# A change to a kernel

A Trainium2 kernel in Tile for eight cores. Each change is traced through the code before it is run; then its result is given, and at the end why.

## The inputs

From the reference program:

~~~python
D_MODEL = 2048
BATCH = 1
SEQ = 256
DEPTH = 1
N_MEM = 256
D_MIX = D_MODEL
D_CONV = 3 * D_MIX // 8
D_POOL = 3 * D_MIX // 8
D_XATT = D_MIX // 4
CONV_HEAD_DIM = 128
CONV_HEADS = D_CONV // CONV_HEAD_DIM
CONV_WIDTH = 3
POOL_WINDOWS = (2, 4, 8, 16)
POOL_GROUPS = len(POOL_WINDOWS)
POOL_GROUP_DIM = D_POOL // POOL_GROUPS
XATT_HEADS = 4
XATT_HEAD_DIM = D_XATT // XATT_HEADS
D_FF = ((8 * D_MODEL // 3 + 255) // 256) * 256
FFN_CONV_WIDTH = 3
D_IN = 3 * D_CONV + D_POOL + D_XATT
EPS = 1e-6
kernel_name = "hybrid_conv_pool_memxattn_block"
_drawn_inputs = setup_float32
def setup_float32(seed: int = 0) -> dict:
    key = jax.random.key(0)
    ks = jax.random.split(key, 18)
    f32 = jnp.float32
    nrm = lambda k, shape, scale: (jax.random.normal(k, shape, f32) * scale)
    gain = lambda k, shape: 1.0 + 0.05 * jax.random.normal(k, shape, f32)
    L = DEPTH
    return {
        "x": jax.random.normal(ks[0], (BATCH, SEQ, D_MODEL), f32),
        "mem": jax.random.normal(ks[1], (BATCH, N_MEM, D_MODEL), f32),
        "g_mix": gain(ks[2], (L, D_MODEL)),
        "g_mem": gain(ks[3], (L, D_MODEL)),
        "w_in": nrm(ks[4], (L, D_MODEL, D_IN), D_MODEL ** -0.5),
        "conv_w": nrm(ks[5], (L, CONV_WIDTH, D_CONV), CONV_WIDTH ** -0.5),
        "pool_w": nrm(ks[6], (L, POOL_GROUPS, POOL_GROUP_DIM, POOL_GROUP_DIM), POOL_GROUP_DIM ** -0.5),
        "pool_scale": gain(ks[7], (L, D_POOL)),
        "w_kv": nrm(ks[8], (L, D_MODEL, 2 * D_XATT), D_MODEL ** -0.5),
        "w_out": nrm(ks[9], (L, D_MIX, D_MODEL), D_MIX ** -0.5),
        "g_ffn": gain(ks[10], (L, D_MODEL)),
        "w_up": nrm(ks[11], (L, D_MODEL, 2 * D_FF), D_MODEL ** -0.5),
        "ffn_conv_w": nrm(ks[12], (L, FFN_CONV_WIDTH, 2 * D_FF), FFN_CONV_WIDTH ** -0.5),
        "ffn_conv_b": nrm(ks[13], (L, 2 * D_FF), 0.01),
        "w_down": nrm(ks[14], (L, D_FF, D_MODEL), D_FF ** -0.5),
        "g_final": gain(ks[15], (D_MODEL,)),
    }
def setup_float32(seed=0):
    import zlib
    import numpy as np
    out = dict(_drawn_inputs(seed))
    spreads = {}
    factors = {'g_mem': 8.0, 'ffn_conv_b': 22.53, 'pool_scale': 7.343, 'g_ffn': 4.476}
    for name, (base, spread) in spreads.items():
        noise = np.random.default_rng([zlib.crc32(name.encode()), seed]).standard_normal(out[name].shape)
        drawn = base * np.exp(spread * noise) if base else spread * noise
        out[name] = __import__('jax').numpy.asarray(drawn.astype(out[name].dtype))
    for name, factor in factors.items():
        out[name] = (out[name] * factor).astype(out[name].dtype)
    return out
def setup_inputs():
    return {k: jnp.asarray(v).astype(jnp.bfloat16) for k, v in setup_float32(0).items()}
~~~

## The kernel

This version passes the check below. Lines that stand in the diff are not repeated here, as marked.

~~~python
import math
import numpy as np
import concourse.bass as bass
from concourse import mybir
from concourse.libnrt import PhysicalAddress, logical_to_physical_core_id, get_dma_mask_from_physical
from concourse.kernels.custom_comms.operand import DstId, remote_transfer
BF = mybir.dt.bfloat16
F32 = mybir.dt.float32
ACTF = mybir.ActivationFunctionType
ALU = mybir.AluOpType
AX = mybir.AxisListType
EPS = 1e-6
S, D, NF = 256, 2048, 704
SCALE = 1.0 / math.sqrt(128.0)
WINDOWS = (2, 4, 8, 16)
def input_shard_spec():
    q = ("core_b", "hbm")
    c8 = ("core_b", "hbm", "core_a")
    r8 = ("core_a", "core_b", "hbm")
    return {
        "x": (None, None, q),
        "mem": (None, None, q),
        "w_in": (None, q, None),
        "w_kv": (None, q, None),
        "w_out": (None, None, c8),
        "w_down": (None, None, c8),
        "g_ffn": (None, c8),
        "g_final": (c8,),
        "g_mix": (None, q),
        "g_mem": (None, q),
        "conv_w": (None, None, r8),
        "pool_scale": (None, r8),
        "pool_w": (None, ("core_a", "core_b"), None, "hbm"),
    }
def _pool_consts():
    p = np.zeros((4, 256, 256), np.float32)
    for g, k in enumerate(WINDOWS):
        for t in range(256):
            lo = max(0, t - k + 1)
            p[g, lo:t + 1, t] = 1.0 / (t + 1 - lo)
            p[g, t, t] -= 1.0
    return np.concatenate([p[:, :128, :], p[:, 128:, 128:]], axis=2)
def _np_bf16(a):
    import ml_dtypes
    return a.astype(ml_dtypes.bfloat16)
def kernel(tc, ins, outs):
    nc = tc.nc
    out = outs[0]
    ident_d = nc.inline_tensor(_np_bf16(np.eye(128, dtype=np.float32)))
    pool_d = nc.inline_tensor(_np_bf16(_pool_consts()))
    SEMS = 22
    pid = nc.sync.partition_id()
    qa = pid // 4
    with tc.sbuf_pool(name="sb", bufs=1) as sb, tc.psum_pool(name="ps", bufs=7) as pp:
        def t(shape, dt=BF, name=None):
            return sb.tile(shape, dt, name=name)
        def ps(shape, dt=F32):
            return pp.tile(shape, dt, tag="ps", name="ps")
        sa_cm = tc.sbuf_pool(name="sa", bufs=1)
        sa = sa_cm.__enter__()
        def ta(shape, dt=BF, name=None):
            return sa.tile(shape, dt, name=name)
        rKV = t([128, 4, 516], name="rKV")
        rQ = t([128, 4, 134], name="rQ")
        rCC = t([128, 4, 384], name="rCC")
# ... lines 66 to 78 stand in the diff
        sCB = t([128, 4, 192], name="sCB")
        sPV = t([128, 2, 384], name="sPV")
        shared = [rKV, rQ, rCC, rCB, rPV, eATT, eCV, ePL, *eX, eSQ, *eA, *eO, *eS]
        SP = nc.sync
        gates = {}
        def gate(name, *dmas):
            gates.setdefault(name, []).extend(dmas)
        def release(name, inst):
            for d in gates.pop(name):
                tc.add_manual_dep(d.ins, inst.ins.name, mybir.DependencyInfo(
                    mybir.DependencyClass.Sync, mybir.DependencyReason.DATA), reason="gate")
        wz = t([128, 512], name="wz")
        nc.vector.memset(wz[:], 0.0)
        ident = t([128, 128], name="ident")
        nc.scalar.dma_start(out=ident[:], in_=ident_d[:, :])
        memt = ta([128, 2, 512], name="memt")
        SP.dma_start(out=memt[:], in_=ins["mem"][0].rearrange("(t p) d -> p t d", p=128))
        vG = t([8, 128], name="vG")
        vA = t([6, 128], name="vA")
        vB = t([6, 2, 4, 128], name="vB")
        nc.vector.memset(vB[:], 0.0)
        nc.vector.memset(vA[:], 0.0)
        r4 = lambda ap: ap[0].rearrange("(k p) -> k p", p=128)
        nc.scalar.dma_start(out=vG[0:4, :], in_=r4(ins["g_mem"]))
        nc.scalar.dma_start(out=vG[4:8, :], in_=r4(ins["g_mix"]))
# ... lines 104 to 121 stand in the diff
        PQ.dma_start(out=vA[5:6, 0:96], in_=ins["pool_scale"][:, :])
        pcst = t([128, 384], name="pcst")
        pcd = pool_d[:, :, :].rearrange("g p f -> p g f")
        gate("small", SP.dma_start(out=pcst[:].unsqueeze(1), in_=pcd[:, bass.ds(pid // 2, 1), :]))
        pw = t([96, 2, 96], name="pw")
# ... lines 127 to 133 stand in the diff
        ups = [(lo, hi, gv, c, a) for lo, hi in ((0, 384), (384, 704)) for gv in range(2) for c in range(2) for a in range(2)]
        def load_up(n):
            lo, hi, gv, c, a = ups[n]
            d = SP.dma_start(out=wup[c][:, 4 * a:4 * a + 4, gv * 704 + lo:gv * 704 + hi],
# ... lines 138 to 145 stand in the diff
            off = pid * 704 + gv * 5632
            SP.dma_start(out=vB[0:5, gv, 0:3, :], in_=fcw[:, bass.ds(off, 640)].rearrange("k (i p) -> i k p", p=128))
            SP.dma_start(out=vB[5:6, 0, 0:3, 64 * gv:64 * gv + 64], in_=fcw[:, bass.ds(off + 640, 64)].unsqueeze(0))
            SP.dma_start(out=vB[0:5, gv, 3, :], in_=fcb[0, bass.ds(off, 640)].rearrange("(i p) -> i p", p=128))
            SP.dma_start(out=vB[5:6, 0, 3, 64 * gv:64 * gv + 64], in_=fcb[:, bass.ds(off + 640, 64)])
        gfin = t([128, 256], name="gfin")
        SP.dma_start(out=gfin[:], in_=ins["g_final"][:].unsqueeze(0).broadcast_to([128, 256]))
# ... lines 153 to 177 stand in the diff
            sem = iter(cc.sems)
            def quad(*sends):
                sm = [next(sem) for _ in sends]
                for arm in tc.SwitchCoreId([mybir.EngineType.Pool], n=256):
                    lg, node = arm.logical % 128, arm.node_id_4
                    me_r = lg % 8
                    a, j = me_r // 4, me_r % 4
                    me = logical_to_physical_core_id(lg, node, trn_type="TRN2")
                    for s, (dst, src_of) in zip(sm, sends):
                        tr = []
                        for dj in range(4):
                            other = logical_to_physical_core_id(lg - me_r + 4 * a + dj, node, trn_type="TRN2")
                            full = get_dma_mask_from_physical(me, other)
                            mask = 0xF << (4 * dj)
                            assert full & mask == mask, (lg, node, dj, hex(full))
                            pa = PhysicalAddress.from_phys(other)
                            tr.append(remote_transfer(dst_ids=[DstId(rid=pa.rid, pnc=pa.pnc)], dma_engine_mask=mask,
                                                      remote_sem=s.sem, src=src_of(dj), dst=dst[:, j, :]))
# ... lines 196 to 220 stand in the diff
                hl = t([128, 2 * n], name=name)
                nc.vector.tensor_copy(hl[:, 0:n], src)
                nc.vector.tensor_tensor(hl[:, n:2 * n], src, hl[:, 0:n], ALU.subtract)
                return hl
            def proj(xT, w, n, tt):
                p = ps([128, n])
                for k in range(4):
                    nc.tensor.matmul(p[:], xT[:, k, tt * 128:tt * 128 + 128], w[:, k, :], start=k == 0, stop=k == 3)
                return p
            def evict(tt, o, i):
# ... lines 231 to 378 stand in the diff
            px = [ps([128, 256]) for _ in range(2)]
            cs = [slice(c * 128, c * 128 + 128) for c in range(2)]
            for c in range(2):
# ... lines 382 to 396 stand in the diff
            def ssq_send():
                pss = ps([1, 256])
                for c in range(2):
# ... lines 400 to 406 stand in the diff
            sa_cm.__exit__(None, None, None)
            sl_cm = tc.sbuf_pool(name="sl", bufs=1, reuse_waits="tile")
            sl = sl_cm.__enter__()
            pB = ps([128, 2, 4, 6], BF)
            for gv in range(2):
                for w in range(4):
                    nc.tensor.transpose(pB[:, gv, w, :], vB[:, gv, w, :], ident[0:6, 0:6])
            vecB = t([128, 2, 4, 6], F32, name="vecB")
            nc.vector.tensor_copy(vecB[:], pB[:])
            def vb(gv, w, i):
                return vecB[:, gv, w, i:i + 1]
            wmx = [t([128, 8, 128], name=f"wmx{c}") for c in range(2)]
            def up_mm(p, gv, i, c):
                for r in range(8):
                    l = wup[c][:, r, gv * 704 + i * 128:gv * 704 + i * 128 + 128] if i < 5 else wmx[c][:, r, :]
                    nc.tensor.matmul(p[:], l, eX[c][:, r, :], start=c + r == 0, stop=c + r == 8)
            gates_ = {}
            pend = []
            def head(p, gv, i):
                uu = sl.tile([128, 256], F32, name="uu", bufs=3)
                nc.vector.tensor_mul(uu[:], p[:], rsb[:])
                v = sl.tile([128, 256], F32, name="uv", bufs=6)
                nc.scalar.activation(v[:], uu[:], ACTF.Identity, bias=vb(gv, 3, i), scale=vb(gv, 2, i))
                tail()
                pend.append((uu, v, gv, i))
            def tail():
                if not pend:
                    return
                uu, v, gv, i = pend.pop()
                for w in (1, 2):
                    nc.vector.scalar_tensor_tensor(v[:, w:], uu[:, :256 - w], vb(gv, 2 - w, i), v[:, w:], ALU.mult, ALU.add)
                n = 128 if i < 5 else 64
                if gv == 0:
                    sg = sl.tile([128, 256], F32, name="sg", bufs=6)
                    nc.scalar.activation(sg[0:n, :], v[0:n, :], ACTF.Silu)
                    gates_[i] = sg
                    if i < 5:
                        return
                    vm = sl.tile([64, 256], F32, name="vmix")
                    nc.vector.tensor_copy(vm[:], v[64:128, :])
                    v = vm
                a = t([n, 256], name=f"a{i}")
# ... lines 449 to 455 stand in the diff
                        p = ps([128, 256])
                        for c in range(2):
                            up_mm(p, gv, i, c)
                        head(p, gv, i)
                    tail()
                    continue
                pg = {i: ps([128, 256]) for i in tiles}
                for c in range(2):
                    for i in tiles:
                        up_mm(pg[i], 0, i, c)
                        if c == 0 and i == 0:
                            ssq_send()
                for c in range(2):
                    for gv in range(2):
                        nc.gpsimd.tensor_copy(wmx[c][:, :, gv * 64:gv * 64 + 64], wup[c][:, :, gv * 704 + 640:gv * 704 + 704])
# ... lines 471 to 478 stand in the diff
                for i in tiles:
                    p = ps([128, 256])
# ... lines 481 to 487 stand in the diff
                    if i < 0:
                        for c in range(2):
                            l, h = max(lo, c * 128), min(hi, c * 128 + 128)
# ... lines 491 to 544 stand in the diff
~~~

## The check

Each version is built for the chip and then run in the instruction-level simulator with its race detector on. The run must end, and the outputs must be finite and agree with the reference within bounds. A version can fail by a data race, a semaphore race, a deadlock, NaN or inf, wrong values, a read of memory that it has not written, or a refusal by the build. The simulator fills memory that was never written with NaN and refuses most reads of bytes that still belong to an earlier tile. Tile gives a tile its slot at its first write; tiles of one tag take their slots in the order in which the code first writes them, while other ready work may be reordered; a deadlock over slots is found when the kernel is built. The race detector takes semaphore waits and drains, with what follows from them, as order. Queue order serves between TensorE's matmuls and transposes, except in the row-tile case below; on another engine it does not order a compute instruction's write after an earlier compute instruction's read, whatever the distance. It also counts as data races, when nothing orders them, two engines on one PSUM bank and 32-partition quadrant, reads included; two matmuls from different row tiles of one tiling mode into one bank and quadrant; and two Pool instructions in which different Q7 cores both read or both write the same 16 partitions, the cores being counted from each operand's start partition. A wait on an engine's compute instruction covers its earlier compute instructions. Most reads of SBUF or PSUM bytes last written under another tensor's name are refused, padding included.

## Change 1, to the kernel above

~~~diff
--- before.py
+++ after.py
@@ -66,13 +66,13 @@
         rCB = t([128, 4, 192], name="rCB")
         rPV = t([128, 4, 384], name="rPV")
         eATT = t([128, 8, 128], name="eATT")
-        eCV = t([96, 8, 256], name="eCV")
-        ePL = t([96, 8, 256], name="ePL")
+        eCV = t([128, 6, 256], name="eCV")
+        ePL = t([128, 6, 256], name="ePL")
         eX = [t([128, 8, 256], name=f"eX{c}") for c in range(2)]
         eSQ = t([8, 256], F32, name="eSQ")
-        eA = [t([128 if i < 5 else 64, 8, 256], name=f"eA{i}") for i in range(6)]
-        eO = [t([128, 8, n], name=f"eO{i}") for i, n in enumerate((256, 128, 128))]
-        eS = [t([128, 8, 2 * n], name=f"eS{n}") for n in (1, 2)]
+        eA = [t([128, 8 if i < 5 else 4, 256], name=f"eA{i}") for i in range(6)]
+        eO = [t([128, 8, n], name=f"eO{i}") for i, n in enumerate((256, 192, 64))]
+        eS = [t([128, 8, n], F32, name=f"eS{n}") for n in (1, 2)]
         sKV = t([128, 2, 516], name="sKV")
         sQ = t([128, 4, 134], name="sQ")
         sCC = t([128, 4, 384], name="sCC")
@@ -104,18 +104,16 @@
         wkv = ta([128, 4, 512], name="wkv")
         kvd = ins["w_kv"][0].rearrange("(k p) f -> p k f", p=128)
         SP.dma_start(out=wkv[:, :, 0:256], in_=kvd[:, :, bass.ds(qa * 256, 256)])
-        SP.dma_start(out=wkv[:, :, 256:512], in_=kvd[:, :, bass.ds(qa * 256 + 512, 256)])
         xt = ta([128, 2, 512], name="xt")
         SP.dma_start(out=xt[:], in_=ins["x"][0].rearrange("(t p) d -> p t d", p=128))
+        SP.dma_start(out=wkv[:, :, 256:512], in_=kvd[:, :, bass.ds(qa * 256 + 512, 256)])
         wind = ins["w_in"][0].rearrange("(k p) f -> p k f", p=128)
         wq = ta([128, 4, 256], name="wq")
         SP.dma_start(out=wq[:], in_=wind[:, :, bass.ds(qa * 256 + 3072, 256)])
         wcv = ta([128, 3, 4, 384], name="wcv")
         wpv = ta([128, 4, 384], name="wpv")
-        for i, off in enumerate((768, 1536, 0, 2304)):
-            d = SP.dma_start(out=wcv[:, i] if i < 3 else wpv[:], in_=wind[:, :, bass.ds(qa * 384 + off, 384)])
-            if i >= 2:
-                gate("in2", d)
+        for i, off in ((0, 768), (1, 1536), (3, 2304), (2, 0)):
+            SP.dma_start(out=wcv[:, i] if i < 3 else wpv[:], in_=wind[:, :, bass.ds(qa * 384 + off, 384)])
         PQ = nc.gpsimd
         PQ.dma_start(out=vA[0:2, :], in_=r4(ins["g_ffn"]))
         PQ.dma_start(out=vA[2:5, 0:96], in_=ins["conv_w"][0])
@@ -127,7 +125,7 @@
         gate("small", SP.dma_start(out=pw[:], in_=ins["pool_w"][0, 0].rearrange("(k p) f -> p k f", p=96)))
         xown = t([128, 2, 256], name="xown")
         gate("small", SP.dma_start(out=xown[:], in_=ins["x"][0].rearrange("(t p) d -> p t d", p=128)[:, :, bass.ds(qa * 256, 256)]))
-        wo96 = t([96, 16, 256], name="wo96")
+        wo96 = t([128, 12, 256], name="wo96")
         wo128 = t([128, 4, 256], name="wo128")
         wup = [t([128, 8, 1408], name=f"wup{c}") for c in range(2)]
         upd = ins["w_up"][0].rearrange("(j a c p) f -> c p a j f", j=4, a=2, c=2, p=128)
@@ -138,8 +136,8 @@
                              in_=upd[c, :, a, :, bass.ds(pid * 704 + gv * 5632 + lo, hi - lo)])
             gate(f"up{n}", d)
         gate("wo", SP.dma_start(out=wo128[:], in_=ins["w_out"][0, 1536:2048].rearrange("(k p) f -> p k f", p=128)))
-        for lo in (0, 8):
-            gate("wo", SP.dma_start(out=wo96[:, lo:lo + 8], in_=ins["w_out"][0, 96 * lo:96 * lo + 768].rearrange("(k p) f -> p k f", p=96)))
+        for lo in (0, 6):
+            gate("wo", SP.dma_start(out=wo96[:, lo:lo + 6], in_=ins["w_out"][0, 128 * lo:128 * lo + 768].rearrange("(q i) f -> q i f", i=6)))
         fcw = ins["ffn_conv_w"][0]
         fcb = ins["ffn_conv_b"][:, :]
         for gv in range(2):
@@ -153,25 +151,26 @@
         for n in range(16):
             load_up(n)
         wdm = t([128, 8, 5, 256], name="wdm")
-        wdt = t([64, 8, 256], name="wdt")
+        wdt = t([128, 4, 256], name="wdt")
         wdd = ins["w_down"][0].rearrange("(r k) f -> k r f", r=8)
         for i in (0, 1, 2, 5, 3, 4):
             if i < 5:
                 gate(f"down{i}", SP.dma_start(out=wdm[:, :, i, :], in_=wdd[128 * i:128 * i + 128]))
             else:
-                gate(f"down{i}", SP.dma_start(out=wdt[:], in_=wdd[640:704]))
+                for r in range(8):
+                    gate(f"down{i}", SP.dma_start(out=wdt[16 * r:16 * r + 16], in_=ins["w_down"][0, 704 * r + 640:704 * r + 704].rearrange("(p i) f -> p i f", i=4)))
         pwarm = pp.tile([128, 512], F32, tag="warm", name="warm", bufs=1)
         def warm(k):
             for _ in range(k):
                 nc.tensor.matmul(pwarm[:], wz[:, 0:128], wz[:], start=True, stop=True)
         warm(6)
         nc.scalar.preload_act_table_set("natural_log_exp_and_others")
+        ones_b = t([128, 1], name="ones_b")
+        nc.vector.memset(ones_b[:], 1.0)
         epsc = t([128, 1], F32, name="epsc")
         nc.vector.memset(epsc[:], EPS)
-        ones_b = t([128, 1], name="ones_b")
-        nc.vector.memset(ones_b[:], 1.0)
         ones8 = t([8, 128], F32, name="ones8")
-        nc.vector.memset(ones8[:], 1.0)
+        nc.vector.memset(ones8[:], 1.0 / D)
         ET = mybir.EngineType
         with tc.manual_schedule(engines={ET.PE, ET.DVE, ET.Activation, ET.Pool, ET.SP}), \
                 tc.collective(replica_groups=[list(range(8))], shared_outs=[b[:] for b in shared], sems=SEMS) as cc:
@@ -196,25 +195,30 @@
                         cc.remote_dma_fused(tr)
                 for s, (dst, _) in zip(sm, sends):
                     cc.wait_inc(s, 16, acquire=[dst[:]])
-            def allg(dst, src, pat="R p f -> S p R f"):
+            def allg(dst, src, pat="R p f -> S p R f", **sizes):
                 s = next(sem)
-                inc = cc.remote_dma_broadcast_einops(dst, src, remote_sem=s, repeat=pat)
+                inc = cc.remote_dma_broadcast_einops(dst, src, remote_sem=s, repeat=pat, sizes=sizes or None)
                 cc.wait_inc(s, inc, acquire=[dst])
             sq_junk = t([128, 512], name="sqj")
-            def prep_t(src):
-                pT = [ps([128, 2, 256], BF) for _ in range(2)]
+            def prep_t(src, nb, after0=None):
+                kb = 4 // nb
+                pT = [ps([128, kb, 256], BF) for _ in range(nb)]
                 for k in range(4):
                     for tt in range(2):
-                        nc.tensor.transpose(pT[k // 2][:, k % 2, tt * 128:tt * 128 + 128], src[:, tt, k * 128:k * 128 + 128], ident[:])
-                return pT
-            def prep_e(pT, gcol, xT):
-                for k in range(2):
-                    nc.vector.tensor_scalar_mul(xT[:, k, :], pT[0][:, k, :], vecG[:, gcol + k:gcol + k + 1])
-                    nc.scalar.activation(xT[:, 2 + k, :], pT[1][:, k, :], ACTF.Copy, scale=vecG[:, gcol + 2 + k:gcol + 3 + k])
+                        nc.tensor.transpose(pT[k // kb][:, k % kb, tt * 128:tt * 128 + 128], src[:, tt, k * 128:k * 128 + 128], ident[:])
+                    if k == 0 and after0:
+                        after0()
+                return [pT[k // kb][:, k % kb, :] for k in range(4)]
+            def prep_e(pT, gcol, xT, act):
+                for k in range(4):
+                    if k in act:
+                        nc.scalar.activation(xT[:, k, :], pT[k], ACTF.Copy, scale=vecG[:, gcol + k:gcol + k + 1])
+                    else:
+                        nc.vector.tensor_scalar_mul(xT[:, k, :], pT[k], vecG[:, gcol + k:gcol + k + 1])
             def prep_s(src, name):
                 ss = t([128, 2], F32, name=name + "ss")
                 for tt in range(2):
-                    nc.scalar.activation(sq_junk[:], src[:, tt, :], ACTF.Square, accum_out=ss[:, tt:tt + 1])
+                    nc.scalar.activation(sq_junk[:], src[:, tt, :], ACTF.Square, scale=D ** -0.5, accum_out=ss[:, tt:tt + 1])
                 return ss
             def hilo(name, src):
                 n = src.shape[1]
@@ -231,148 +235,158 @@
                 return nc.scalar.copy(o, i) if tt else nc.vector.tensor_copy(o, i)
             def rsum(o, ap):
                 nc.vector.tensor_reduce(o, ap.rearrange("p s (h n) -> p n s h", h=2), AX.XY, ALU.add)
-            def rstd(r):
-                nc.scalar.activation(r[:], r[:], ACTF.Ln, bias=epsc[:], scale=1.0 / D)
-                nc.scalar.activation(r[:], r[:], ACTF.Exp, scale=-0.5)
+            def rstd(o, ms):
+                nc.scalar.activation(o, ms, ACTF.Ln, bias=epsc[0:o.shape[0]])
+                nc.scalar.activation(o, o, ACTF.Exp, scale=-0.5)
             memT = ta([128, 4, 256], name="memT")
             xT = ta([128, 4, 256], name="xT")
-            pmT = prep_t(memt)
-            pvg = ps([128, 8], BF)
-            nc.tensor.transpose(pvg[:], vG[:], ident[0:8, 0:8])
             vecG = t([128, 8], F32, name="vecG")
-            nc.vector.tensor_copy(vecG[:], pvg[:])
-            warm(2)
-            prep_e(pmT, 0, memT)
+            def vec_g():
+                pvg = ps([128, 8], BF)
+                nc.tensor.transpose(pvg[:], vG[:], ident[0:8, 0:8])
+                nc.vector.tensor_copy(vecG[:], pvg[:])
+            def proj2(xT, w):
+                p = ps([128, 2, 256])
+                for k in range(4):
+                    for tt in range(2):
+                        nc.tensor.matmul(p[:, tt, :], xT[:, k, tt * 128:tt * 128 + 128], w[:, k, :], start=k + tt == 0, stop=k + tt == 4)
+                return p
+            def hview(ap):
+                return ap.rearrange("p h (t c) -> p h t c", t=2)
+            pmT = prep_t(memt, 4, vec_g)
+            prep_e(pmT, 0, memT, (1, 3))
             ssm = prep_s(memt, "mem")
+            p = proj2(memT, wkv[:, :, 0:256])
+            nc.vector.tensor_copy(hview(sKV[:, :, 0:256]), p[:].rearrange("p t (h c) -> p h t c", h=2))
+            pxT = prep_t(xt, 2)
+            prep_e(pxT, 4, xT, (2, 3))
+            p = proj2(memT, wkv[:, :, 256:512])
+            release("small", nc.scalar.copy(hview(sKV[:, :, 256:512]), p[:].rearrange("p t (h c) -> p h t c", h=2)))
             hlm = hilo("hlm", ssm[:])
             nc.vector.tensor_copy(sKV[:, :, 512:516], hlm[:].unsqueeze(1).broadcast_to([128, 2, 4]))
-            def kv_evict(tt, p):
-                for h in range(2):
-                    o = sKV[:, h, 0:512].rearrange("p (kv t c) -> p kv t c", kv=2, t=2)[:, :, tt, :]
-                    e = evict(tt, o, p[:].rearrange("p (kv h c) -> p kv h c", kv=2, h=2)[:, :, h, :])
-                return e
-            p = proj(memT, wkv, 512, 0)
-            pxT = prep_t(xt)
-            prep_e(pxT, 4, xT)
-            kv_evict(0, p)
-            p = proj(memT, wkv, 512, 1)
-            release("in2", kv_evict(1, p))
             ssx = prep_s(xt, "x")
-            for tt in range(2):
-                p = proj(xT, wq, 256, tt)
-                evict(0, sQ[:].rearrange("p (h t) c -> p h t c", h=2)[:, :, tt, 0:128], p[:].rearrange("p (h c) -> p h c", h=2))
+            p = proj2(xT, wq)
+            e = nc.vector.tensor_copy(sQ[:].rearrange("p (h t) c -> p h t c", h=2)[:, :, :, 0:128], p[:].rearrange("p t (h c) -> p h t c", h=2))
+            release("wo", e)
+            hlx = hilo("hlx", ssx[:])
             hlx = hilo("hlx", ssx[:])
             nc.vector.tensor_copy(sQ[:, :, 128:132], hlx[:].unsqueeze(1).broadcast_to([128, 4, 4]))
             for tt in range(2):
                 nc.vector.tensor_copy(sQ[:, tt::2, 132:134], hlx[:, tt::2].unsqueeze(1).broadcast_to([128, 2, 2]))
-            for i in range(3):
+            for i in range(4):
+                w = (wcv[:, 0], wcv[:, 1], wpv, wcv[:, 2])[i]
                 for tt in range(2):
-                    p = proj(xT, wcv[:, i], 384, tt)
-                    o = sCC[:, :, tt * 192 + i * 96:tt * 192 + i * 96 + 96] if i < 2 else sCB[:, :, tt * 96:tt * 96 + 96]
-                    e = evict(tt, o, p[:].rearrange("p (j c) -> p j c", j=4))
-                if i == 1:
-                    release("small", e)
+                    p = proj(xT, w, 384, tt)
+                    if i < 2:
+                        o = sCC[:, :, tt * 192 + i * 96:tt * 192 + i * 96 + 96]
+                    elif i == 2:
+                        o = sPV[:, :, tt * 192:tt * 192 + 192]
+                    else:
+                        o = sCB[:, :, tt * 96:tt * 96 + 96]
+                    e = evict(tt, o, p[:].rearrange("p (j c) -> p j c", j=2 if i == 2 else 4))
+                if i == 2:
+                    release("up0", e)
                     pA = ps([128, 6], BF)
                     nc.tensor.transpose(pA[:], vA[:], ident[0:6, 0:6])
-                    vecA = t([128, 6], F32, name="vecA")
-                    nc.vector.tensor_copy(vecA[:], pA[:])
-                    dcw = t([96, 3, 96], name="dcw")
-                    for w in range(3):
-                        nc.vector.tensor_scalar_mul(dcw[:, w, :], ident[0:96, 0:96], vecA[0:96, 2 + w:3 + w])
             quad((rKV, lambda dj: sKV[:, dj // 2, :]), (rQ, lambda dj: sQ[:, dj, :]),
-                 (rCC, lambda dj: sCC[:, dj, :]), (rCB, lambda dj: sCB[:, dj, :]))
-            ppv = [proj(xT, wpv, 384, tt) for tt in range(2)]
-            rm = t([128, 2], F32, name="rm")
-            rx = t([128, 3], F32, name="rx")
-            rsum(rm[:], rKV[:, :, 512:516])
-            rstd(rm)
-            for tt in range(2):
-                evict(tt, sPV[:, :, tt * 192:tt * 192 + 192], ppv[tt][:].rearrange("p (h c) -> p h c", h=2))
-            quad((rPV, lambda dj: sPV[:, dj // 2, :]))
+                 (rCC, lambda dj: sCC[:, dj, :]), (rPV, lambda dj: sPV[:, dj // 2, :]))
+            quad((rCB, lambda dj: sCB[:, dj, :]))
+            rmx = t([128, 5], F32, name="rmx")
+            rm, rx = rmx[:, 0:2], rmx[:, 2:5]
             dm = t([128, 2, 128], name="dm")
+            dx = t([128, 2, 128], name="dx")
+            rsum(rm, rKV[:, :, 512:516])
+            rsum(rx[:, 0:2], rQ[:, :, 128:132])
+            rsum(rx[:, 2:3], rQ[:, :, 132:134])
+            rstd(rmx[:], rmx[:])
             for tt in range(2):
                 nc.vector.tensor_scalar_mul(dm[:, tt, :], ident[:], rm[:, tt:tt + 1])
-            rsum(rx[:, 0:2], rQ[:, :, 128:132])
-            rsum(rx[:, 2:3], rQ[:, :, 132:134])
-            rstd(rx)
+            for tt in range(2):
+                nc.vector.tensor_scalar_mul(dx[:, tt, :], ident[:], rx[:, tt:tt + 1])
+            vecA = t([128, 6], F32, name="vecA")
+            nc.vector.tensor_copy(vecA[:], pA[:])
+            dcw = t([96, 3, 96], name="dcw")
             pq = ps([128, 128])
             for s in range(4):
                 nc.tensor.matmul(pq[:], rQ[:, s, 0:128], ident[:], start=s == 0, stop=s == 3)
+            qT = t([128, 128], name="qT")
+            nc.vector.tensor_copy(qT[:], pq[:])
             pk = ps([128, 256])
             for tt in range(2):
                 for s in range(4):
                     nc.tensor.matmul(pk[:, tt * 128:tt * 128 + 128], rKV[:, s, tt * 128:tt * 128 + 128], dm[:, tt, :], start=s == 0, stop=s == 3)
-            dx = t([128, 2, 128], name="dx")
-            qT = t([128, 128], name="qT")
-            nc.vector.tensor_copy(qT[:], pq[:])
-            for tt in range(2):
-                nc.vector.tensor_scalar_mul(dx[:, tt, :], ident[:], rx[:, tt:tt + 1])
             kT = t([128, 256], name="kT")
-            e = nc.scalar.copy(kT[:], pk[:])
-            release("wo", e)
+            nc.scalar.copy(kT[:], pk[:])
+            st = t([128, 5], F32, name="st")
+            nc.vector.tensor_scalar_mul(st[:, 0:1], rx[:, 2:3], SCALE)
+            pc = [None] * 3
+            def conv_in(i):
+                pc[i] = ps([96, 256])
+                for tt in range(2):
+                    for s in range(4):
+                        nc.tensor.matmul(pc[i][:, tt * 128:tt * 128 + 128], (rCC[:, s, tt * 192 + i * 96:tt * 192 + i * 96 + 96] if i < 2 else rCB[:, s, tt * 96:tt * 96 + 96]), dx[:, tt, :], start=s == 0, stop=s == 3)
+            ppo = [None] * 2
+            pld = t([96, 2, 256], name="pld")
+            def pool_in(c):
+                ppo[c] = ps([96, 256])
+                for s in range(4):
+                    nc.tensor.matmul(ppo[c][:], rPV[:, s, c * 96:c * 96 + 96], pcs[:, 0:256], start=s == 0, stop=False)
+                for s in range(4):
+                    nc.tensor.matmul(ppo[c][:, 128:256], rPV[:, s, 192 + c * 96:192 + c * 96 + 96], pcs[:, 256:384], start=False, stop=s == 3)
+            conv_in(1)
+            cx = t([96, 256], F32, name="cx")
+            nc.scalar.copy(cx[:], pc[1][:])
             psc = ps([128, 256])
             nc.tensor.matmul(psc[:], qT[:], kT[:], start=True, stop=True)
-            st = t([128, 5], F32, name="st")
-            nc.vector.tensor_scalar_mul(st[:, 0:1], rx[:, 2:3], SCALE)
+            pcs = t([128, 384], name="pcs")
+            nc.vector.tensor_scalar_mul(pcs[:, 0:256], pcst[:, 0:256], rx[:, 0:1])
+            nc.vector.tensor_scalar_mul(pcs[:, 256:384], pcst[:, 256:384], rx[:, 1:2])
             nc.vector.reduce_max(st[:, 1:2], psc[:], AX.X)
             nc.vector.tensor_scalar(st[:, 4:5], st[:, 1:2], st[:, 0:1], -1.0, ALU.mult, ALU.mult)
             pe = t([128, 256], name="pe")
             nc.scalar.activation(pe[:], psc[:], ACTF.Exp, bias=st[:, 4:5], scale=st[:, 0:1], accum_out=st[:, 2:3])
-            pc = [None] * 3
-            for i in (1, 0, 2):
-                pc[i] = ps([96, 256])
-                for tt in range(2):
-                    for s in range(4):
-                        nc.tensor.matmul(pc[i][:, tt * 128:tt * 128 + 128], (rCC[:, s, tt * 192 + i * 96:tt * 192 + i * 96 + 96] if i < 2 else rCB[:, s, tt * 96:tt * 96 + 96]), dx[:, tt, :], start=s == 0, stop=s == 3)
-            pcs = t([128, 384], name="pcs")
-            nc.vector.tensor_scalar_mul(pcs[:, 0:256], pcst[:, 0:256], rx[:, 0:1])
-            nc.vector.tensor_scalar_mul(pcs[:, 256:384], pcst[:, 256:384], rx[:, 1:2])
-            cx = t([96, 256], F32, name="cx")
-            nc.scalar.copy(cx[:], pc[1][:])
+            conv_in(0)
+            u = t([96, 256], name="u")
+            nc.vector.tensor_mul(u[:], cx[:], pc[0][:])
             nc.vector.reciprocal(st[:, 3:4], st[:, 2:3])
             pn = t([128, 256], name="pn")
             nc.vector.tensor_scalar_mul(pn[:], pe[:], st[:, 3:4])
-            u = t([96, 256], name="u")
-            nc.vector.tensor_mul(u[:], cx[:], pc[0][:])
+            for w in range(3):
+                nc.vector.tensor_scalar_mul(dcw[:, w, :], ident[0:96, 0:96], vecA[0:96, 2 + w:3 + w])
+            pool_in(0)
             pt = [ps([128, 128], BF) for _ in range(2)]
             pT = t([128, 2, 128], name="pT")
             for tt in range(2):
                 nc.tensor.transpose(pt[tt][:], pn[:, tt * 128:tt * 128 + 128], ident[:])
             nc.vector.tensor_scalar_mul(pT[:, 0, :], pt[0][:], rm[:, 0:1])
             nc.scalar.activation(pT[:, 1, :], pt[1][:], ACTF.Copy, scale=rm[:, 1:2])
+            conv_in(2)
             cbs = t([96, 256], F32, name="cbs")
             nc.scalar.copy(cbs[:], pc[2][:])
+            nc.vector.tensor_copy(pld[:, 0, :], ppo[0][:])
             pcv = ps([96, 256])
             for w in (2, 1, 0):
                 sh = 2 - w
                 nc.tensor.matmul(pcv[:, sh:], dcw[:, w, :], u[:, :256 - sh], start=w == 2, stop=w == 0)
             cvo = t([96, 256], name="cvo")
-            release("up0", nc.vector.tensor_mul(cvo[:], pcv[:], cbs[:]))
-            allg(eCV[:], cvo[:])
+            nc.vector.tensor_mul(cvo[:], pcv[:], cbs[:])
+            allg(eCV[:], cvo[:], "R (p i) f -> S (R p) i f", p=16)
+            pool_in(1)
+            nc.scalar.copy(pld[:, 1, :], ppo[1][:])
             po = ps([128, 128])
             for tt in range(2):
                 for s in range(4):
                     nc.tensor.matmul(po[:], rKV[:, s, 256 + tt * 128:256 + tt * 128 + 128], pT[:, tt, :], start=tt + s == 0, stop=tt + s == 4)
             att = t([128, 128], name="att")
-            nc.scalar.copy(att[:], po[:])
+            nc.vector.tensor_copy(att[:], po[:])
             allg(eATT[:], att[:])
-            ppo = [ps([96, 256]) for _ in range(2)]
-            for c in range(2):
-                for s in range(4):
-                    nc.tensor.matmul(ppo[c][:], rPV[:, s, c * 96:c * 96 + 96], pcs[:, 0:256], start=s == 0, stop=False)
-                for s in range(4):
-                    nc.tensor.matmul(ppo[c][:, 128:256], rPV[:, s, 192 + c * 96:192 + c * 96 + 96], pcs[:, 256:384], start=False, stop=s == 3)
-            pld = t([96, 2, 256], name="pld")
-            nc.vector.tensor_copy(pld[:, 0, :], ppo[0][:])
-            nc.scalar.copy(pld[:, 1, :], ppo[1][:])
             pp2 = ps([96, 256])
             for c in range(2):
                 nc.tensor.matmul(pp2[:], pw[:, c, :], pld[:, c, :], start=c == 0, stop=c == 1)
             plo = t([96, 256], name="plo")
             e = nc.vector.tensor_scalar_mul(plo[:], pp2[:], vecA[0:96, 5:6])
-            for i in (1, 2):
-                release(f"up{i}", e)
-            allg(ePL[:], plo[:])
+            release("up1", e)
+            allg(ePL[:], plo[:], "R (p i) f -> S (R p) i f", p=16)
             x1r = t([128, 2, 256], name="x1r")
             x1g = t([128, 2, 256], name="x1g")
             x1q = t([128, 2, 256], name="x1q")
@@ -382,15 +396,15 @@
                 for tt in range(2):
                     nc.tensor.matmul(px[c][:, tt * 128:tt * 128 + 128], xown[:, tt, cs[c]], ident[:], start=tt == 0, stop=False)
             for c in range(2):
-                for r in range(8):
+                for r in range(6):
                     nc.tensor.matmul(px[c][:], wo96[:, r, cs[c]], eCV[:, r, :], start=False, stop=False)
             for c in range(2):
                 for h in range(4):
                     nc.tensor.matmul(px[c][:], wo128[:, h, cs[c]], eATT[:, 2 * h:2 * h + 2, :].rearrange("p a t -> p (a t)"), start=False, stop=False)
-                for r in range(8):
-                    nc.tensor.matmul(px[c][:], wo96[:, 8 + r, cs[c]], ePL[:, r, :], start=False, stop=r == 7)
+                for r in range(6):
+                    nc.tensor.matmul(px[c][:], wo96[:, 6 + r, cs[c]], ePL[:, r, :], start=False, stop=r == 5)
                 e = nc.vector.tensor_scalar_mul(x1g[:, c, :], px[c][:], vecA[:, c:c + 1])
-                release(f"up{3 + c}", e)
+                release(f"up{2 + c}", e)
                 allg(eX[c][:], x1g[:, c, :])
                 nc.scalar.copy(x1r[:, c, :], px[c][:])
                 nc.scalar.activation(x1q[:, c, :], x1r[:, c, :], ACTF.Square)
@@ -400,7 +414,7 @@
                     nc.tensor.matmul(pss[:], ones_b[:], x1q[:, c, :], start=c == 0, stop=c == 1)
                 ssr = t([1, 256], F32, name="ssr")
                 e = nc.vector.tensor_copy(ssr[:], pss[:])
-                for i in range(5, 16):
+                for i in range(4, 16):
                     release(f"up{i}", e)
                 release("down0", e)
                 allg(eSQ[:], ssr[:], "R p f -> S (R p) f")
@@ -449,7 +463,7 @@
                 e = nc.vector.tensor_mul(a[:], gates_[i][0:n, :], v[:])
                 for d in {0: (1,), 1: (2,), 2: (5, 3, 4)}.get(i, ()):
                     release(f"down{d}", e)
-                allg(eA[i][:], a[:])
+                allg(eA[i][:], a[:], *(("R p f -> S p R f",) if i < 5 else ("R (p i) f -> S (R p) i f",)), **({} if i < 5 else {"p": 16}))
             for tiles in ((0, 1, 2), (5, 3, 4)):
                 if tiles[0]:
                     for gv, i in ((0, 3), (0, 4), (0, 5), (1, 3), (1, 4)):
@@ -471,8 +485,7 @@
                 prs = ps([128, 256])
                 nc.tensor.matmul(prs[:], ones8[:], eSQ[:], start=True, stop=True)
                 rsb = t([128, 256], F32, name="rsb")
-                nc.scalar.activation(rsb[:], prs[:], ACTF.Ln, bias=epsc[:], scale=1.0 / D)
-                nc.scalar.activation(rsb[:], rsb[:], ACTF.Exp, scale=-0.5)
+                rstd(rsb[:], prs[:])
                 nc.scalar.preload_act_table_set("silu_and_others")
                 for i in tiles:
                     head(pg[i], 0, i)
@@ -481,7 +494,6 @@
                     for c in range(2):
                         up_mm(p, 1, i, c)
                     head(p, 1, i)
-            nc.scalar.preload_act_table_set("natural_log_exp_and_others")
             TS = [slice(tt * 128, tt * 128 + 128) for tt in range(2)]
             def down(p, tt, lo, hi, tiles):
                 for i in tiles:
@@ -491,54 +503,56 @@
                             if l < h:
                                 nc.tensor.matmul(p[:, l - lo:h - lo], x1r[:, c, TS[tt]], ident[:, l - c * 128:h - c * 128], start=l == lo, stop=False)
                         continue
-                    for r in range(8):
+                    for r in range(8 if i < 5 else 4):
                         w = wdm[:, r, i, lo:hi] if i < 5 else wdt[:, r, lo:hi]
                         nc.tensor.matmul(p[:], eA[i][:, r, TS[tt]], w, start=False, stop=i == 4 and r == 7)
             def payload(p, pay, sso, lo, hi):
+                nc.scalar.activation(sq_junk[:, lo:hi], p[:], ACTF.Square, scale=D ** -0.5, accum_out=sso)
                 nc.vector.tensor_mul(pay[:, lo:hi], p[:], gfin[:, lo:hi])
-                nc.scalar.activation(sq_junk[:, lo:hi], p[:], ACTF.Square, accum_out=sso)
+            def fscale(eng, ov, ev, rf):
+                if eng is nc.scalar:
+                    nc.scalar.activation(ov, ev, ACTF.Copy, scale=rf)
+                else:
+                    eng.tensor_scalar_mul(ov, ev, rf)
             def final(tt, parts):
                 rf = t([128, 1], F32, name=f"rf{tt}")
                 nc.vector.tensor_reduce(rf[:], eS[tt][:], AX.XY, ALU.add)
-                rstd(rf)
+                nc.gpsimd.tensor_scalar(rf[:], rf[:], EPS, -0.5, ALU.add, ALU.pow)
                 o = sl.tile([128, 2048], BF, name=f"o{tt}")
-                ov = o[:].rearrange("p (j a c) -> p a j c", j=4, a=2)
-                c0 = 0
-                for n, e in enumerate(parts):
-                    w = e.shape[2]
-                    ev = e[:].rearrange("p (a j) c -> p a j c", a=2)
-                    ovc = ov[:, :, :, c0:c0 + w]
-                    if n == len(parts) - 1:
-                        nc.scalar.activation(ovc[:, 1, 4 - 512 // w:], ev[:, 1, 4 - 512 // w:], ACTF.Copy, scale=rf[:])
-                        nc.vector.tensor_scalar_mul(ovc[:, 0], ev[:, 0], rf[:])
-                        if w > 128:
-                            nc.vector.tensor_scalar_mul(ovc[:, 1, 0:2], ev[:, 1, 0:2], rf[:])
-                    else:
+                for jh in range(2):
+                    ov = o[:, jh * 1024:jh * 1024 + 1024].rearrange("p (j a c) -> p a j c", j=2, a=2)
+                    c0 = 0
+                    for e, engs in parts:
+                        w = e.shape[2]
+                        ev = e[:].rearrange("p (a j) c -> p a j c", a=2)[:, :, 2 * jh:2 * jh + 2]
                         for a in range(2):
-                            nc.vector.tensor_scalar_mul(ovc[:, a], ev[:, a], rf[:])
-                    c0 += w
-                return nc.sync.dma_start(out=out[0, TS[tt], :], in_=o[:])
-            p0, p1a, p1b = ps([128, 256]), ps([128, 128]), ps([128, 128])
+                            fscale(engs[jh], ov[:, a, :, c0:c0 + w], ev[:, a], rf[:])
+                        c0 += w
+                    if tt:
+                        eng = (nc.sync, nc.scalar)[jh]
+                        eng.dma_start(out=out[0, TS[tt], jh * 1024:jh * 1024 + 1024], in_=o[:, jh * 1024:jh * 1024 + 1024])
+                if not tt:
+                    return nc.sync.dma_start(out=out[0, TS[tt], :], in_=o[:])
+            W1 = 192
+            p0, p1a, p1b = ps([128, 256]), ps([128, W1]), ps([128, 256 - W1])
             down(p0, 0, 0, 256, (-1, 0, 1, 2))
-            down(p1a, 1, 0, 128, (-1, 0, 1))
-            down(p1b, 1, 128, 256, (-1, 0, 1))
+            down(p1a, 1, 0, W1, (-1, 0, 1))
+            down(p1b, 1, W1, 256, (-1, 0, 1))
             down(p0, 0, 0, 256, (5, 3, 4))
             pay = [t([128, 256], name=f"pay{tt}") for tt in range(2)]
-            sso = t([128, 3], F32, name="sso")
-            payload(p0, pay[0], sso[:, 0:1], 0, 256)
+            sso = [t([128, 1], F32, name="sso0"), t([128, 2], F32, name="sso1")]
+            payload(p0, pay[0], sso[0][:], 0, 256)
             allg(eO[0][:], pay[0][:])
-            hl = hilo("hlo0", sso[:, 0:1])
-            allg(eS[0][:], hl[:])
-            down(p1a, 1, 0, 128, (2, 5, 3, 4))
-            payload(p1a, pay[1], sso[:, 1:2], 0, 128)
-            allg(eO[1][:], pay[1][:, 0:128])
-            down(p1b, 1, 128, 256, (2, 5, 3, 4))
-            gate("out0", final(0, (eO[0],)))
-            payload(p1b, pay[1], sso[:, 2:3], 128, 256)
-            allg(eO[2][:], pay[1][:, 128:256])
-            hl = t([128, 4], name="hlo1")
-            nc.vector.tensor_copy(hl[:, 0:2], sso[:, 1:3])
-            release("out0", nc.vector.tensor_tensor(hl[:, 2:4], sso[:, 1:3], hl[:, 0:2], ALU.subtract))
-            allg(eS[1][:], hl[:])
-            final(1, (eO[1], eO[2]))
+            allg(eS[0][:], sso[0][:])
+            down(p1a, 1, 0, W1, (2, 5, 3, 4))
+            payload(p1a, pay[1], sso[1][:, 0:1], 0, W1)
+            allg(eO[1][:], pay[1][:, 0:W1])
+            down(p1b, 1, W1, 256, (2, 5, 3, 4))
+            V, A = nc.vector, nc.scalar
+            gate("out0", final(0, ((eO[0], (V, V)),)))
+            payload(p1b, pay[1], sso[1][:, 1:2], W1, 256)
+            e = allg(eO[2][:], pay[1][:, W1:256])
+            release("out0", V.memset(ones8[:], 0.0))
+            allg(eS[1][:], sso[1][:])
+            final(1, ((eO[1], (V, A)), (eO[2], (V, V))))
             sl_cm.__exit__(None, None, None)
~~~

### Trace

1. Hunks in order:
   - Buffers: `eCV`, `ePL` become [128,6,256], `eA5` [128,4,256], `eO` widths 256/192/64, and `eS` fp32 [128,8,n].
   - Loads: `wkv`, `xt`, `wcv` and `wpv` are reordered and gate "in2" goes. `wo96` is [128,12,256] and `wdt` is [128,4,256] from eight DMAs.
   - Constants: `ones8` holds 1/D.
   - Helpers: `allg` takes sizes, `prep_t`/`prep_e` take a tile count and an engine list, and `Square` takes a scale. `rstd(o, ms)` and `proj2` are new.
   - Projections and attention: reordered, with `rmx` holding `rm` and `rx`, and `hlx = hilo(...)` present twice.
   - Out-projection, `release` indices, `down`, `payload`, `final` and the tail sends are changed.

2. Does the re-blocked layout still pair activations with weights? `allg(eCV[:], cvo[:], "R (p i) f -> S (R p) i f", p=16)` sends row p*6+i of rank R to partition 16R+p, index i. `wo96` is loaded from rows 128*lo to 128*lo+767 as "(q i) f -> q i f", i=6, so partition q, index i holds row 6q+i. With q = 16R+p this is 96R+6p+i, the same global row. `lo=0` covers 0..767 and `lo=6` covers 768..1535, which `ePL` meets through `wo96[:, 6 + r, ...]`. The loops run r = 0..5, with stop at r==5.
   For the tail, `wdt[16 * r:16 * r + 16]` takes rows 704r+640+4p+i, and `eA5` puts row 4p+i of rank r on the same partition and index. Four contractions of 128 replace eight of 64. The pairing holds.

3. Is the source form "(p i) f" legal when a later dim steps partitions? The Trainium skill's DMA page warns that the DGE applies later steps inside a partition's row. Here the grouped rows are 96 consecutive partitions in natural order, and only the destination regroups, with partition (R p) as its leading dim and i, f inside the row. How `remote_dma_broadcast_einops` lowers the pattern is not printed. No printed line produces a wrong address, so this stays a residual risk.

4. Does `proj2` accumulate rightly with two halves in one bank? [128,2,256] fp32 is 2048 bytes, one bank. `start=k + tt == 0` fires only at k=0, tt=0 and clears the bank's bits. The k=0, tt=1 matmul finds clear bits and overwrites; k=1..3 add. `stop=k + tt == 4` occurs only at k=3, tt=1. The Trainium skill's PSUM page gives exactly this idiom, so both halves are right.

5. K and V views: columns 0:256 of `wkv` are (h c) and go to `hview(sKV[:, :, 0:256])` as p h t c, with t=2 and c=128. This is the old "(kv t c)" place for kv=0, and 256:512 is kv=1. For `sQ`, view and source are both [128,2,2,128]. `sPV` takes tt*192, j=2, c=192, as before. `wpv` sits at projection index 2 and `wcv[:, 2]` at index 3, going to `sCB`. All match.

6. Do two engines share a PSUM bank in `prep_e`? With nb=4 every k has its own tile. With nb=2, tile 0 holds k=0,1 (VectorE) and tile 1 holds k=2,3 (ScalarE, `(2, 3)`). No sharing.

7. Does `hlx` written twice break something? Both calls make a [128,4] tile named "hlx" in a bufs=1 pool. The first tile's accesses are its copy and subtract; nothing later reads it, since the Python name is rebound. The second first-write needs the release of a tile whose last access is already earlier on VectorE, so no cycle arises. Tile's slot release orders the new write after the old read. Every column is rewritten before `sQ[:, :, 128:132]` reads it. The duplicate only costs time.

8. PSUM slots, seven of tag "ps". The memory prep first-writes pT0, pvg, pT1, pT2, pT3, then p and pxT0; pxT1 is eighth and needs a released slot, and pvg is read by the `vecG` copy with no dependence on it. From `pA` on: pA, p, p, pq, pk, pc1, psc take seven slots. pc0, ppo0, pt0, pt1, pc2, pcv, ppo1, po and pp2 each need some released slot: the two projections are evicted before `quad`, `vecA` is copied before `qT` on VectorE and waits only on already issued work, and pq (`qT`), pk (`kT`), pc1 (`cx`), psc (`pe`), pc0 (`u`) and ppo0 (`pld` half 0) have their readers too. Each reader sits earlier on its queue than anything waiting on the new tile. No cycle.

9. Do the gates block the SP queue? Its written order is inputs, small, wo, vectors, up0..15, down. "small" comes at the V copy, needing `memt` and `wkv`, issued earlier. "wo" comes at the `sQ` copy, "up0" at the `sPV` eviction, "up1" at `plo`, "up2"/"up3" at `x1g`, and 4..15 with "down0" in `ssq_send`. The matmul before `ssq_send` uses gv=0, c=0, entries 0 and 1, both already released. down5's eight DMAs share one list, which one release pops. "in2" has no remaining use.

10. Semaphores: quads 4+1, `eCV`/`eATT`/`ePL` 3, `eX` 2, `eSQ` 1, `eA` 6, `eO` 3, `eS` 2, total 22 = `SEMS`.

11. Scaling: `Square` with D**-0.5 sums to x²/D, so `Ln` needs only eps. `prs` uses 1/2048 weights on unscaled `eSQ`. `final` adds EPS and raises to -0.5 in fp32. The `reduce` over XY of [128,8,n] gives [128,1]. `rmx` columns 0:5 are all written by three `rsum` calls before `rstd`.

12. Tail: `down(p1a, 1, 0, 192)` issues c=0 over 0:128 with start, then c=1 over 128:192 without, onto cleared bits. `p1b` starts at l=192 and uses `ident[:, 64:128]`. In `final`, half jh holds j=2jh, 2jh+1, and `ev` picks the same ranks; widths 192+64 fill c=0..255. GpSimd touches only `rf` in SBUF. It waits on `eS` arrivals, which peers send before their own `final`, so no cross-core cycle forms. "out0" waits for the `ones8` memset, whose only reader finished long before, and that memset waits on nothing from SP.

13. Space: `eCV`, `ePL`, `eA5`, `wo96` and `wdt` all shrink per partition, and `eO[1]` grows by what `eO[2]` gives up.

14. Forecast: no fault found on the printed lines. The riskiest new access is the regrouped `eCV`/`ePL`/`eA5` broadcast, closed on addressing by the weight loads "(q i) f" and "(p i) f". The unprinted einops lowering and the pow on GpSimd remain the doubt. A pass is expected.

Verdict before the run: it passes the check (chance of passing: 80 in 100).

### Result

The version was refused by the build.

~~~text
AssertionError: tensor_scalar on nc.gpsimd: op0=add and op1=pow must each be one of bypass, add, subtract, mult, max, min, is_equal, is_gt, is_ge, is_le, is_lt, the Pool engine's TENSOR_SCALAR op set (neuron-cc: NCC_IXCG966 "Instruction engine check failed (Pool)"; a bit-vector op pair is a Vector-engine-only form there, NCC_IBIR766). not_equal and the bit-vector ops run on nc.vector.tensor_scalar; divide, pow, mod and abs_max on neither engine's tensor_scalar
~~~

## Trying a fix

The build refuses `nc.gpsimd.tensor_scalar(rf[:], rf[:], EPS, -0.5, ALU.add, ALU.pow)` in `final`: its op1 is `pow`, while the message admits only bypass, add, subtract, mult, max, min and four comparisons on Pool. Change 1 put that line in place of `rstd(rf)`. The message also says that `pow` is on neither engine's `tensor_scalar`, so moving the line to `nc.vector` would not help. A repair must supply (rf + EPS) to the power -0.5 by a permitted route. `rstd` does this with `Ln`, bias `epsc`, and then `Exp` scaled by -0.5; `Square` has already divided by D. As these run after `Silu`, the preload of "natural_log_exp_and_others" before `TS`, which the change removed, is needed again at its old place. No other printed line uses `pow`.

~~~diff
--- before.py
+++ after.py
@@ -495,4 +495,5 @@
                         up_mm(p, 1, i, c)
                     head(p, 1, i)
+            nc.scalar.preload_act_table_set("natural_log_exp_and_others")
             TS = [slice(tt * 128, tt * 128 + 128) for tt in range(2)]
             def down(p, tt, lo, hi, tiles):
@@ -518,5 +519,5 @@
                 rf = t([128, 1], F32, name=f"rf{tt}")
                 nc.vector.tensor_reduce(rf[:], eS[tt][:], AX.XY, ALU.add)
-                nc.gpsimd.tensor_scalar(rf[:], rf[:], EPS, -0.5, ALU.add, ALU.pow)
+                rstd(rf[:], rf[:])
                 o = sl.tile([128, 2048], BF, name=f"o{tt}")
                 for jh in range(2):
~~~

The refused instruction is gone, and `rstd` on a [128,1] fp32 tile takes the form already used for `rmx`. ScalarE waits for `eS[0]` before `payload(p1b, ...)`, as the passing version did, and peers send it without needing that payload, so no cycle forms. No tile or semaphore is added. The refusal may have hidden a later fault, above all in the regrouped broadcasts `(p i) f` or the repeated `hlx`, but a pass is more likely. Chance of passing: 77 in 100.

The patched version passed the check.

The run confirms that `rstd(rf[:], rf[:])` with the restored preload builds and passes; the patched version was not run on a chip. It cures the fault and gives up two small parts of the change: `rf`'s root on Pool and the removal of the preload. Two statements need correcting: for "four comparisons", the message lists five. The preload "is needed again" is unproven, since no run tested that hunk alone. No other printed line needs the same mend.

## Why change 1 failed

The rule that decides the case is a whitelist of operators for Pool's `tensor_scalar`, applied to each of the two operators separately. It comes from the build's message. Before the change, `final` used ScalarE's activation functions for the root, so no ALU operator list applied to it. The mean still reaches `rstd` already divided by D, so the value is the one that the change intended.

On a chip. The build refuses this version, so no program exists and nothing reaches a chip.

The trace in hindsight. Step 12 fell short. It met the call and wrote, truly, "GpSimd touches only `rf` in SBUF", which checks memory but not the operator. Step 11 passed the same line on its arithmetic: "`final` adds EPS and raises to -0.5 in fp32". Step 14 named "the pow on GpSimd" as a doubt, yet only after the unprinted einops lowering, and forecast a pass.

It was assumed that an `ALU` member is accepted by every engine that offers `tensor_scalar`. The printed code gave only a hint: `pow` appears nowhere else, every other reciprocal root goes through `Ln` and `Exp`, and Pool's other printed compute call is a `tensor_copy`. The operator list itself is only in the message. The patched version keeps the repeated `hlx` of step 7 and the regrouped broadcasts of steps 2 and 3, and it passes with them.

To carry over. When a change moves arithmetic to another engine's `tensor_scalar`, check each ALU operator against that engine's accepted set, not only the operand's memory; `pow` is accepted by neither Pool's nor VectorE's form.
